# A change to a kernel

A Trainium2 kernel in raw Bass. Each change is traced through the code before it is run; then its result is given, and at the end why.

## The inputs

From the reference program:

~~~python
D_MODEL = 1024
BATCH = 1
SEQ = 512
DEPTH = 2
EPS = 1e-6
NEG_INF = -1e30
FORCED_SCORE = 1e9
NSA_HEADS = 8
NSA_KV_GROUPS = 2
NSA_HEAD_DIM = 64
CMP_BLOCK = 32
CMP_STRIDE = 16
CMP_HIDDEN = 256
SEL_BLOCK = 64
SEL_TOP_N = 16
WINDOW = 512
NSA_Q_BLOCK = 64
MLA_HEADS = 8
MLA_Q_RANK = 256
MLA_KV_RANK = 128
MLA_NOPE_DIM = 64
MLA_ROPE_DIM = 32
MLA_V_DIM = 64
ROPE_THETA = 10000.0
ATTN_Q_BLOCK = 128
REL_BUCKETS = 32
REL_MAX_DIST = 128
CONV_WIDTH = 3
D_FF = 2816
N_EXPERTS = 8
TOP_K = 2
D_FF_EXPERT = 1408
MOE_ROW_BLOCK = 256
NSA_Q_W = NSA_HEADS * NSA_HEAD_DIM
NSA_KV_W = NSA_KV_GROUPS * NSA_HEAD_DIM
NSA_GATE_W = NSA_HEADS * 3
EVEN_IN_SIZES = (NSA_Q_W,) + (NSA_KV_W,) * 6 + (NSA_GATE_W, MLA_Q_RANK, MLA_KV_RANK, MLA_ROPE_DIM)
EVEN_IN_W = sum(EVEN_IN_SIZES)
MIX_OUT_W = NSA_HEADS * NSA_HEAD_DIM + MLA_HEADS * MLA_V_DIM
CHUNK = 64
SSM_WIDTH = D_MODEL // 4
SSM_GROUP = 16
SSM_GROUPS = SSM_WIDTH // SSM_GROUP
SSM_STATE = 64
GMLP_WIDTH = D_MODEL // 4
def setup_inputs(seed=0):
    out = dict(first_inputs(seed))
    for name, value in second_inputs(seed + 1).items():
        if name != "x":
            out[name + "_2"] = value
    return out
def setup_inputs(seed=0):
    import zlib
    import numpy as np
    out = dict(_drawn_inputs(seed))
    spreads = {}
    factors = {'nsa_q_norm': 7.212,
     'nsa_k_norm': 3.805,
     'nsa_cmp_pos': 2.939,
     'mla_cq_norm': 3.705,
     'mla_ckv_norm': 3.895,
     'mla_q_norm': 4.744,
     'mla_k_norm': 5.407,
     'moe_b_router': 3.222,
     'attn_norm_g_2': 3.213,
     'ssm_a_re_2': 64.0,
     'ssm_a_im_2': 38.568,
     'ssm_log_dt_2': 40.048,
     'ssm_b_re_2': 53.88,
     'ssm_b_im_2': 53.64,
     'ssm_c_re_2': 54.096,
     'ssm_c_im_2': 54.704,
     'ssm_b_glu_2': 64.0,
     'gmlp_v_g_2': 8.0,
     'gmlp_b_s_2': 7.371,
     'q_norm_g_2': 8.0,
     'k_norm_g_2': 8.0,
     'lambda_k2_2': 3.829,
     'subln_g_2': 40.933,
     'ffn_norm_g_2': 4.272,
     'conv_b_2': 4.24}
    for name, (base, spread) in spreads.items():
        noise = np.random.default_rng([zlib.crc32(name.encode()), seed]).standard_normal(out[name].shape)
        drawn = base * np.exp(spread * noise) if base else spread * noise
        out[name] = jnp.asarray(drawn.astype(out[name].dtype))
    for name, factor in factors.items():
        out[name] = (out[name] * factor).astype(out[name].dtype)
    return out
~~~

## The kernel

This version passes the check below. Parts that the changes do not touch are left out, as marked.

~~~python
import math
from contextlib import ExitStack
import numpy as np
import concourse.bass as bass
from concourse import mybir
F32 = mybir.dt.float32
F32R = mybir.dt.float32r
I32 = mybir.dt.int32
U32 = mybir.dt.uint32
ALU = mybir.AluOpType
ACT = mybir.ActivationFunctionType
P = 128
T = 512
NT = T // P
D = 1024
KD = D // P
HN, DH = 8, 64
NC = 31
QK = 96
FF = 2816
KF = FF // P
NE, FE = 8, 1408
KE = FE // P
CAP = 160
TAIL = CAP - P
SHARED = 6
VECS = 544
PER_BANK = 512 // CAP
L2 = 2
OT2 = 768
EPS = 1e-6
BIG = -1e30
BUCKETS, MAX_DIST = 32, 128
REV = T + P
BANKS = 8
# ... lines 36 to 41 left out
SLOTS = 5
SLOT = KD * 256
UNIT = SLOT // 2
UNITS = 3
ROUND = 12582912.0
TWO_PI_HI = 6.28125
TWO_PI_LO = 2 * math.pi - 6.28125
CONST = {}
# ... lines 50 to 56 left out
CONSTS = _at
EARLY = P + 2
def shape_constants():
    f = np.float32
    c = np.zeros((P, CONSTS), f)
    def put(name, a):
        at, w = CONST[name]
        a = np.asarray(a, f)
        c[:a.shape[0], at:at + w] = a
# ... lines 66 to 81 left out
    def angles(half):
        inv = f(10000.0) ** (-np.arange(half, dtype=f) / f(half))
        return (pos[:, None] * inv.astype(f)[None, :]).astype(f).T
# ... lines 85 to 96 left out
    put("iota", np.tile(np.arange(CAP), (P, 1)))
# ... lines 98 to 102 left out
    put("linit", np.tile(li, (P, 1)))
    put("omli", np.tile(1 - li, (P, 1)))
# ... lines 105 to 115 left out
def build(nc, A, out, upto=99):
    ctx = ExitStack()
    with ctx:
        def sb(name, n):
            return ctx.enter_context(nc.sbuf_tensor(name, [P, n], F32))
        x = sb("x", NT * D)[:, :].rearrange("p (t d) -> p t d", t=NT)
        turns = ExitStack()
        x_hi = turns.enter_context(nc.sbuf_tensor("x_hi", [P, KD * T], F32R))[:, :].rearrange("p (k t) -> p k t", k=KD)
# ... lines 124 to 129 left out
        scat_r = turns.enter_context(nc.sbuf_tensor("scatter_parts", [P, 6 * D], F32R))
        turns.close()
        hid_r = turns.enter_context(nc.sbuf_tensor("hid_parts", [P, 2 * KE * T], F32R))
        x_lo = turns.enter_context(nc.sbuf_tensor("x_lo", [P, KD * T], F32R))[:, :].rearrange("p (k t) -> p k t", k=KD)
        unit_r = turns.enter_context(nc.sbuf_tensor("unit_parts", [P, UNITS * 2 * UNIT], F32R))
        turns.enter_context(nc.sbuf_tensor("between", [P, 25856 - 2 * KE * T - KD * T - UNITS * 2 * UNIT], F32))
        whole = turns.enter_context(nc.sbuf_tensor("whole", [P, 2 * T], F32))
# ... lines 137 to 143 left out
        psum = [ctx.enter_context(nc.psum_tensor(f"bank{i}", [P, 512], F32)) for i in range(BANKS)]
        most_i = ctx.enter_context(nc.sbuf_tensor("most_i", [P, 1], I32))
        t5_dram = nc.dram_tensor("t5_skew", (P * HN * REV,), F32).ap()
        s5_dram = nc.dram_tensor("s5_stream", (L2 * 8 * P * S5_ROW,), F32).ap().rearrange(
            "(l j p n) -> l j p n", l=L2, j=8, p=P)
        def region(base, *dims):
            n = int(np.prod(dims))
            ap = arena[:, base:base + n]
            if len(dims) == 2:
                return ap.rearrange("p (a b) -> p a b", a=dims[0])
            return ap
        def c(name):
            at, w = CONST[name]
            return cst[:, at:at + w]
# ... lines 158 to 169 left out
        SCR = 22784
# ... lines 171 to 175 left out
        Z = region(18688, 4, T)
        X = region(18688 + 2048, 2, 16 * 62)
# ... lines 178 to 196 left out
        cacc = region(SCR + 4 * T, 2, T)
        slotT = scat_r[:, 0:2 * D].rearrange("p (e b t) -> p e b t", e=2, b=2)
        y_hi = scat_r[:, 2 * D:4 * D].rearrange("p (b d) -> p b d", b=2)
        y_lo = scat_r[:, 4 * D:6 * D].rearrange("p (b d) -> p b d", b=2)
        hid_hi = hid_r[:, 0:KE * T].rearrange("p (k t) -> p k t", k=KE)
        hid_lo = hid_r[:, KE * T:2 * KE * T].rearrange("p (k t) -> p k t", k=KE)
# ... lines 203 to 242 left out
        def small_cols(n, of=small):
            at = _s[0]
            _s[0] += n
            return small[:, at:at + n]
# ... lines 247 to 278 left out
        def s5(name):
            at, w = S5_AT[name]
            return sp_[:, at:at + w]
        made = {}
        def S(name):
            if name not in made:
                made[name] = ctx.enter_context(nc.semaphore(name))
            return made[name]
# ... lines 287 to 296 left out
        def over(key):
            return len(key) > 1 and str(key[1]).startswith("over")
        def filled_sem(key):
            return (over_filled if over(key) else bank_filled)[number[key] % BANKS], number[key] // BANKS + 1
        def bank(key):
            return psum[number[key] % BANKS]
        def wait_filled(eng, key):
            eng.wait_ge(*filled_sem(key))
            return bank(key)
        def drained_sem(key):
            return (over_drained if over(key) else bank_drained)[number[key] % BANKS]
        def wait_drained(eng, key):
            eng.wait_ge(drained_sem(key), number[key] // BANKS + 1)
        rows = []
        col = {}
        def add_rows(name, n, parts):
            col[name] = sum(r[0] for r in rows)
            rows.append((n, parts))
# ... lines 315 to 336 left out
        def row_pieces():
            at = 0
            for n, parts in rows:
                for c0, w, src in parts:
                    r = 0
                    while r < n:
                        q = (at + r) % P
                        m = min(n - r, P - q)
                        yield rowbuf[q:q + m, (at + r) // P, c0:c0 + w], src[r:r + m, :]
                        r += m
                at += n
        rows_total = 16 * len(list(row_pieces()))
        def vcol(name, i=0, n=1):
            at = col[name] + i
            return vec[:, at:at + n]
        def group(name, raws, n_rows, width, mean, gains, dst, rot=None, final=None):
            return dict(name=name, raws=raws, rows=n_rows, w=width, mean=mean, gains=gains, dst=dst, rot=rot,
                        final=final)
# ... lines 355 to 366 left out
        def groups2(l):
            g = [group(f"dq{h}", 1, P, T, "mean64", [vcol("q_norm_g_2", l)], [None], "d", qD[:, h, :])
                 for h in range(4)]
            return g + [group(f"dk{h}", 1, P, T, "mean64", [vcol("k_norm_g_2", l)], [None], "d", kD[:, h, :])
                        for h in range(4)]
        def keys_of(u, t):
            return 8 * t + 7 if u["kind"] == "cmp" else P * (t + 1)
# ... lines 374 to 407 left out
        def bias_of(u, t):
            n = keys_of(u, t)
            if u["kind"] == "cmp":
                at = T - P + NC - P * t
                return band[:, u["h"], at:at + 16 * (n - 1) + 1:16]
            if u["kind"] in ("sel", "win"):
                return band[:, u["h"], T - n:T]
            return (c("bandm") if u["kind"] == "mla" else c("bandd"))[:, T - n:T]
        NORMS = ["ev_mix", "ev_ffn", "od_mix", "od_ffn", "at0", "ff0", "at1", "ff1"]
# ... lines 417 to 421 left out
        SPLIT_NORMS = ["ev_ffn", "od_mix", "at0", "ff0", "at1", "ff1"]
# ... lines 423 to 427 left out
        def s5_nth(l, i):
            return sum(1 for k in range(8 * l + i) if k % 8 % S5_BUFS == i % S5_BUFS)
        last_down = {2: "out1", 3: "ffn1", 4: "out_od", 5: f"moe{NE - 1}", 6: "out2_0", 7: "ffn2_0",
                     8: "out2_1"}.get(upto, "ffn2_1")
        def xn_of(s, t):
            return xn4[:, t, :] if s == "od_ffn" else xn[:, t % 2, :]
# ... lines 434 to 436 left out
        def _(pe):
            def claim(key):
                n = tiles[over(key)]
                tiles[over(key)] += 1
                assert key not in number, key
                number[key] = n
                if n >= BANKS:
                    pe.wait_ge(drained_sem(key), n // BANKS)
                return psum[n % BANKS]
            def fill(ins, key):
                ins.then_inc(filled_sem(key)[0], 1)
            def chunk(*parts, over=False):
                queue, count = (over_chunks, landed_over) if over else (chunks, landed)
                slot = len(queue) % SLOTS
                count[slot] += 16 * len(parts)
                queue.append([slot, parts, None])
                pe.wait_ge((over_landed if over else slot_landed)[slot], count[slot])
                return ring[:, slot * SLOT:(slot + 1) * SLOT]
            splits = [0]
            def split_chunk(stage, *parts):
                slot = len(chunks) % SLOTS
                landed[slot] += 16 * len(parts)
                size = max(p[0] + p[1] * p[2] for p in parts)
                mine = []
                for a in range(0, size, UNIT):
                    w = min(UNIT, size - a)
                    mine.append(len(units))
                    units.append([stage, ring[:, slot * SLOT + a:slot * SLOT + a + w], (slot_landed[slot], landed[slot]),
                                  None])
                chunks.append([slot, parts, (S("units_split"), len(units))])
                return mine
            def unit(n):
                pe.wait_ge(S("units_split"), n + 1)
                return unit_buf[:, n % UNITS, 0, :], unit_buf[:, n % UNITS, 1, :]
            def matmul3(ps, a, b, start, stop):
                pe.matmul(ps, a[0], b[0], start=start, stop=False)
                pe.matmul(ps, a[0], b[1], start=False, stop=False)
                return pe.matmul(ps, a[1], b[0], start=False, stop=stop)
            def fmajor3(key, n):
                ps = claim(key)
                hi, lo = unit(n)
                for k in range(KD):
                    cut = slice(k * P, (k + 1) * P)
                    ins = matmul3(ps[:, :], (hi[:, cut], lo[:, cut]), (x_hi[:, k, :], x_lo[:, k, :]), k == 0,
                                  k == KD - 1)
                fill(ins, key)
                units[n][3] = filled_sem(key)
            def pair_chunk(stage, Wa, Wb):
                return split_chunk(stage, (0, KD, P, Wa), (KD * P, KD, P, Wb))
            def order(k0, kn, kh):
                steps_ = [(k, t) for k in range(k0, k0 + kn) for t in range(NT)]
                return steps_ if k0 + kn < kh else sorted(steps_, key=lambda s_: s_[1])
# ... lines 489 to 515 left out
            def wait_splits(n):
                splits[0] += n
                pe.wait_ge(S("tile_split"), splits[0])
            def ffn3(stage, s, Wa, Wb, Wd):
                for half in range(2):
                    for j in range(KE * half, KE * (half + 1)):
                        us = pair_chunk(stage, Wa[:, j * P:(j + 1) * P], Wb[:, j * P:(j + 1) * P])
                        for a in range(2):
                            fmajor3(("up", s, j, a), us[a])
                    tmajor3(stage, s + "_half" * (1 - half), KE, hid_hi, hid_lo, Wd[KE * half * P:KE * (half + 1) * P],
                            ready=splits[0])
                    splits[0] += KE
            def release_by(key, back=1):
                (over_chunks if over(key) else chunks)[-back][2] = filled_sem(key)
            def fmajor(key, w, width, at, m, release=False, rows_at=0, reuse=None, src=xnT, n=T):
                ps = claim(key) if reuse is None else reuse
                for k in range(KD):
                    ins = pe.matmul(ps[rows_at:rows_at + m, 0:n], w[:, k * width + at:k * width + at + m],
                                    src[:, k, :], start=k == 0, stop=k == KD - 1)
                if reuse is None:
                    fill(ins, key)
                if release:
                    release_by(key)
                return ins
# ... lines 540 to 616 left out
            def turn_mix(s, src, tiles, first):
                for t in range(NT):
                    for half in range((tiles + 3) // 4):
                        ps = claim(("mt", s, t, half))
                        for k in range(min(4, tiles - 4 * half)):
                            kk = 4 * half + k
                            ins = pe.transpose(ps[:, k * P:(k + 1) * P], src[:, t, kk * P:(kk + 1) * P], c("ident"))
                        fill(ins, ("mt", s, t, half))
                wait_splits(first + NT * ((tiles + 3) // 4))
# ... lines 626 to 647 left out
            def up_pairs(s, n_pairs, Wa, Wb, src=xnT, width=T, after_first=None):
                for j in range(n_pairs):
                    w = chunk((0, KD, P, Wa[:, j * P:(j + 1) * P]), (KD * P, KD, P, Wb[:, j * P:(j + 1) * P]),
                              over=s.startswith("over"))
                    fmajor(("up", s, j, 0), w, P, 0, P, src=src, n=width)
                    fmajor(("up", s, j, 1), w[:, KD * P:], P, 0, P, release=True, src=src, n=width)
                    if j == 0 and after_first:
                        after_first()
# ... lines 656 to 762 left out
                        ins = pe.matmul(ps[0:QK, :], mm1.w[:, k * 8 * QK + h * QK:k * 8 * QK + (h + 1) * QK],
                                        cqT[:, k, :], start=k == 0, stop=k == 1)
                    fill(ins, key)
                    if h == 7:
                        release_by(key)
                elif name[:2] == "mk":
                    h = int(name[2])
                    if h == 0:
                        wait_drained(pe, ("g1", "ckv", "raw", 0))
                        wait_drained(pe, ("kr",))
                        mm1.w = chunk((0, 1, 1024, A["mla_w_ukv"][0]))
                    ps = claim(key)
                    pe.matmul(ps[0:64, :], mm1.w[:, h * P:h * P + 64], ckvT, start=True, stop=True)
                    fill(pe.matmul(ps[64:96, :], c("ident")[64:96, 64:96], krT[64:96, :], start=True, stop=True), key)
            normed(groups1, "g1", mm1)
            wv = mm1.w[:, 0:D].rearrange("p (h d) -> p h d", h=8)[:, :, 64:128]
            for t in range(NT):
                ps = claim(("vm", t))
                fill(pe.matmul(ps[:, :], ckvT[:, t * P:(t + 1) * P], wv, start=True, stop=True), ("vm", t))
            release_by(("vm", NT - 1))
            pe.wait_ge(S("rope_done"), 16)
            wait_drained(pe, ("vm", NT - 1))
            attention("a1")
            wait_drained(pe, ("O", steps["a1"][0] + len(steps["a1"][1]) - 1))
            turn_mix("m1", otok, 8, 0)
            tmajor3("out1", "out1", KD, x_hi, x_lo, A["ev_w_out"][0])
            if upto <= 2:
                return
            norm_stage("ev_ffn")
            ffn3("ffn1", "ffn1", A["ffn_w_gate"][0], A["ffn_w_up"][0], A["ffn_w_down"][0])
            if upto <= 3:
                return
            norm_stage("od_mix")
            W = A["od_w_in"][0]
            for j in range(KD):
                us = pair_chunk("od", W[:, D + j * P:D + (j + 1) * P], W[:, 2 * D + j * P:2 * D + (j + 1) * P])
                fmajor3(("od", j, "c"), us[0])
                fmajor3(("od", j, "u"), us[1])
                if j % 2 == 1:
                    us = pair_chunk("od", W[:, (j - 1) * P:j * P], W[:, j * P:(j + 1) * P])
                    fmajor3(("od", j - 1, "b"), us[0])
                    fmajor3(("od", j, "b"), us[1])
            tmajor3("od", "out_od", KD, hid_hi, hid_lo, A["od_w_out"][0], ready=splits[0])
            splits[0] += KD
            if upto <= 4:
                return
            norm_stage("od_ffn")
            w = chunk((0, KD, 8, A["moe_w_router"][0]))
            ps = claim(("router",))
            for t in range(NT):
                for k in range(KD):
                    ins = pe.matmul(ps[:, t * 8:(t + 1) * 8], xnT[:, k, t * P:(t + 1) * P], w[:, k * 8:(k + 1) * 8],
                                    start=k == 0, stop=k == KD - 1)
            fill(ins, ("router",))
            release_by(("router",))
            ps = claim(("places",))
            pe.wait_ge(S("routed_ready"), 1)
            for t in range(NT):
                for a in range(t + 1):
                    pe.matmul(ps[:, t * 8:(t + 1) * 8], c("before" if a == t else "mean128"),
                              routed[:, a * 8:(a + 1) * 8], start=a == 0, stop=a == t)
            for t in range(NT):
                ins = pe.matmul(ps[:, 32:40], c("mean128"), routed[:, t * 8:(t + 1) * 8], start=t == 0,
                                stop=t == NT - 1)
            fill(ins, ("places",))
            def gather(e):
                pe.wait_ge(S("onehot_ready"), e + 1)
                for k0 in range(0, KD, PER_BANK):
                    ps = claim(("xg", e, k0))
                    for k in range(k0, min(KD, k0 + PER_BANK)):
                        for t in range(NT):
                            ins = pe.matmul(ps[:, (k - k0) * CAP:(k - k0 + 1) * CAP], xn4[:, t, k * P:(k + 1) * P],
                                            onehot[:, t, :], start=t == 0, stop=t == NT - 1)
                    fill(ins, ("xg", e, k0))
                for b, w in ((0, P), (1, TAIL)):
                    ps = claim(("oh", e, b))
                    for t in range(NT):
                        ins = pe.transpose(ps[0:w, t * P:(t + 1) * P], onehot[:, t, b * P:b * P + w], c("ident"))
                    fill(ins, ("oh", e, b))
            def turn_y(e, half):
                if half:
                    wait_drained(pe, ("yt", e, 2 * PER_BANK))
                else:
                    wait_drained(pe, ("yt", e, PER_BANK))
                for b, w in ((0, P), (1, TAIL)):
                    ps = claim(("yb", e, half, b))
                    for q in range(4):
                        ins = pe.transpose(ps[0:w, q * P:(q + 1) * P], yT[:, 4 * half + q, b * P:b * P + w],
                                           c("ident"))
                    fill(ins, ("yb", e, half, b))
            def scatter(e):
                for half in range(2):
                    for b in range(2):
                        wait_drained(pe, ("yb", e, half, b))
                wait_drained(pe, ("oh", e, 1))
                for n in range(2):
                    for t in range(NT):
                        ps = claim(("dn", f"moe{e}", n, t))
                        for b, w in ((0, P), (1, TAIL)):
                            for part in (y_hi, y_lo):
                                ins = pe.matmul(ps[:, :], slotT[0:w, e % 2, b, t * P:(t + 1) * P],
                                                part[0:w, b, n * 512:(n + 1) * 512],
                                                start=b == 0 and part is y_hi, stop=b == 1 and part is y_lo)
                        fill(ins, ("dn", f"moe{e}", n, t))
            def turn_s5(q):
                pe.wait_ge(S("s5_wide_ready"), q + 1)
                for i in range(4):
                    ps = claim(("s5x", q, i))
                    for k in range(4):
                        ins = pe.transpose(ps[:, k * P:(k + 1) * P],
                                           s5_wide[:, i // 2, (i % 2) * T + k * P:(i % 2) * T + (k + 1) * P], c("ident"))
                    fill(ins, ("s5x", q, i))
            gather(0)
            for e in range(NE):
                wait_drained(pe, ("xg", e, 2 * PER_BANK))
                up_pairs(f"moe{e}", KE, A["moe_w_gate"][0, e], A["moe_w_up"][0, e], xg, CAP,
                         (lambda e=e: turn_y(e - 1, 1)) if e else None)
                if e:
                    scatter(e - 1)
                if e + 1 < NE:
                    gather(e + 1)
                wait_drained(pe, ("up", f"moe{e}", KE - 1, 1))
                for m0 in range(0, KD, PER_BANK):
                    ps = claim(("yt", e, m0))
                    for m in range(m0, min(KD, m0 + PER_BANK)):
                        w = chunk((0, KE, P, A["moe_w_down"][0, e][:, m * P:(m + 1) * P]))
                        for k in range(KE):
                            ins = pe.matmul(ps[:, (m - m0) * CAP:(m - m0 + 1) * CAP], w[:, k * P:(k + 1) * P],
                                            hidE[:, k, :], start=k == 0, stop=k == KE - 1)
                        if m + 1 < min(KD, m0 + PER_BANK):
                            used[0] += 1
                            ins.then_inc(S("rows_used"), 1)
                            chunks[-1][2] = (S("rows_used"), used[0])
                    fill(ins, ("yt", e, m0))
                    release_by(("yt", e, m0))
                turn_y(e, 0)
                if e < S5_ROUNDS:
                    turn_s5(e)
            turn_y(NE - 1, 1)
            scatter(NE - 1)
            before_over.append(len(chunks))
            n_tokens = pe.value_load(most_i[0:1, 0:1], min_val=0, max_val=T)
            with pe.If(n_tokens > CAP):
                for i in range(BANKS):
                    n = tiles[False] - 1 - i
                    pe.wait_ge(bank_drained[n % BANKS], n // BANKS + 1)
                for e in range(NE):
                    up_pairs(f"over{e}", KE, A["moe_w_gate"][0, e], A["moe_w_up"][0, e])
                    wait_drained(pe, ("up", f"over{e}", KE - 1, 1))
                    tmajor(f"over{e}", KE, lambda k, e=e: hid[:, 11 * (e % 2) + k, :], A["moe_w_down"][0, e])
                for t in range(NT):
                    wait_drained(pe, ("dn", f"over{NE - 1}", 1, t))
            if upto <= 5:
                return
            for l in range(L2):
                norm_stage(f"at{l}")
                W = A["w_in_2"][l]
                us = pair_chunk(f"in{l}", W[:, 0:P], W[:, P:2 * P])
                fmajor3(("u", l, 0), us[0])
                fmajor3(("u", l, 1), us[1])
                tmajor3(f"in{l}", f"ugv{l}", KD, x_hi, x_lo, W, c0=256, halves=1)
                tmajor3(f"in{l}", f"vd{l}", KD, x_hi, x_lo, W, c0=1792, halves=1)
                s5_loads.append((len(chunks), l, 0, 1))
                ps = claim(("wt", l))
                pe.wait_ge(S("wn_ready"), l + 1)
                for h in range(4):
                    ins = pe.transpose(ps[:, h * P:(h + 1) * P], wn[:, h, :], c("ident"))
                fill(ins, ("wt", l))
                def mm2(g, l=l, W=W):
                    h = int(g["name"][2])
                    at = 768 if g["name"][1] == "q" else 1280
                    if h % 2 == 0:
                        mm2.us = pair_chunk(f"qk{l}", W[:, at + h * P:at + (h + 1) * P],
                                            W[:, at + (h + 1) * P:at + (h + 2) * P])
                    fmajor3((f"g2_{l}", g["name"], "raw", 0), mm2.us[h % 2])
                normed(groups2(l), f"g2_{l}", mm2)
                s5_loads.append((len(chunks), l, 1, 8))
                def spatial_gate():
                    wait_drained(pe, ("wt", l))
                    for t in range(NT):
                        ps = claim(("sgu", l, t))
                        pe.wait_ge(S("vn_ready"), NT * l + t + 1)
                        for h in range(4):
                            ins = pe.matmul(ps[:, h * 64:(h + 1) * 64], wT[:, h, :], vn[:, t, h * 64:(h + 1) * 64],
                                            start=True, stop=True)
                        fill(ins, ("sgu", l, t))
                def state_in(i):
                    n = 8 * l + i
                    pe.wait_ge(s5_landed[i % S5_BUFS], 32 * (s5_nth(l, i) + 1))
                    for m in range(3):
                        ps = claim(("bu", l, i, m))
                        fill(pe.matmul(ps[:, :], s5_mats[i % S5_BUFS][:, m, :], uT[:, i // 4, :], start=True, stop=True),
                             ("bu", l, i, m))
                def state_out(i):
                    ps = claim(("yp", l, i))
                    pe.wait_ge(S("out_parts_ready"), 8 * l + i + 1)
                    for m in range(3):
                        ins = pe.matmul(ps[:, :], s5_mats[i % S5_BUFS][:, 5 - m, :], out_parts[m], start=m == 0,
                                        stop=m == 2)
                    fill(ins, ("yp", l, i))
# ... lines 963 to 996 left out
        def _(sp):
            for t in range(NT):
                sp.dma_start(x[:, t, :], A["x"][0, t * P:(t + 1) * P, :]).then_inc(x_in[t], 16)
            def load(queue, n, sems):
                slot, parts, _ = queue[n]
                if n >= SLOTS:
                    sp.wait_ge(*queue[n - SLOTS][2])
                for part in parts:
                    at, kn, w, src = part[:4]
                    pitch = part[4] if len(part) > 4 else w
                    base = slot * SLOT + at
                    if pitch == w:
# ... lines 1009 to 1049 left out
        def _(act):
            n_link = [0]
            def link(ins):
                n_link[0] += 1
                ins.then_inc(S("act_chain"), 1)
                act.wait_ge(S("act_chain"), n_link[0])
            def drain(ins, key):
                ins.then_inc(drained_sem(key), 1)
# ... lines 1058 to 1064 left out
            def ln_exp_table():
                act.preload_act_table_set("natural_log_exp_and_others")
# ... lines 1067 to 1071 left out
                def scaled(t):
                    act.activation(xn_of(s, t), x[:, t, :], ACT.Copy, scale=rstd[:, t:t + 1])\
                       .then_inc(S("xn_scaled"), 1)
# ... lines 1075 to 1092 left out
            def round_tile(dst):
                src = whole[:, rounded[0] % 2, :]
                if len(dst.shape) == 3:
                    n = dst.shape[1]
                    src = src[:, 0:n * P].rearrange("p (k q) -> p k q", k=n)
                rounded[0] += 1
                act.activation(dst, src, ACT.Copy).then_inc(S("tile_rounded"), 1)
            def round_input(s, t):
                for half in range(2):
                    wait_drained(act, ("nt", s, t, half))
                    round_tile(x_hi[:, 4 * half:4 * half + 4, t * P:(t + 1) * P])
# ... lines 1104 to 1154 left out
            def turn_mix(s, tiles, first):
                for t in range(NT):
                    for half in range((tiles + 3) // 4):
                        wait_drained(act, ("mt", s, t, half))
                        n = min(4, tiles - 4 * half)
                        k0 = first + 4 * half
                        round_tile(x_hi[:, k0:k0 + n, t * P:(t + 1) * P])
# ... lines 1162 to 1210 left out
            def silu_pairs(s, n_pairs, buf=sg, width=T, after_first=None, first=0):
                for j in range(first, first + n_pairs):
                    n = pair[0]
                    pair[0] += 1
                    key = ("up", s, j, 0)
                    if n >= 2:
                        wait_drained(act, pair_keys[n - 2])
                    pair_keys.append(("up", s, j, 1))
                    ps = wait_filled(act, key)
                    drain(act.activation(buf[:, n % 2, :], ps[:, 0:width], ACT.Silu), key)
                    if j == 0 and after_first:
                        after_first()
# ... lines 1223 to 1232 left out
            def round_od(j):
                for i in (j - 2, j - 1):
                    wait_drained(act, ("od", i, "b"))
                    round_tile(hid_hi[:, i, :])
# ... lines 1237 to 1259 left out
            def gather(e):
                for k0 in range(0, KD, PER_BANK):
                    ps = wait_filled(act, ("xg", e, k0))
                    for k in range(k0, min(KD, k0 + PER_BANK)):
                        ins = act.activation(xg[:, k, :], ps[:, (k - k0) * CAP:(k - k0 + 1) * CAP], ACT.Copy,
                                             scale=vcol("od_ffn_norm", k))
                    drain(ins, ("xg", e, k0))
                if e >= 2:
                    wait_filled(act, ("dn", f"moe{e - 2}", 1, NT - 1))
                for b, w in ((0, P), (1, TAIL)):
                    ps = wait_filled(act, ("oh", e, b))
                    drain(act.activation(slotT[0:w, e % 2, b, :], ps[0:w, :], ACT.Copy), ("oh", e, b))
            def turn_y(e, half):
                for b, w in ((0, P), (1, TAIL)):
                    ps = wait_filled(act, ("yb", e, half, b))
                    act.activation(y_hi[0:w, b, half * 512:(half + 1) * 512], ps[0:w, :], ACT.Copy)\
                       .then_inc(S("y_rounded"), 1)
            def turn_s5(q):
                if q:
                    act.wait_ge(S(f"mats_stored{(q - 1) // 2}"), 16 * ((q - 1) % 2 + 1))
                for i in range(4):
                    key = ("s5x", q, i)
                    ps = wait_filled(act, key)
                    drain(act.activation(s5_turned[:, 4 * (i % 2):4 * (i % 2) + 4, (i // 2) * P:(i // 2 + 1) * P],
                                         ps[:, :].rearrange("p (a b) -> p a b", a=4), ACT.Copy,
                                         scale=-1.0 if q % 2 else 1.0), key)
# ... lines 1286 to 1337 left out
                          ("glu", l, m))
                ln_exp_table()
                attention(f"a2_{l}", 8 * S5_STEPS - 3)
                j_last = steps[f"a2_{l}"][0] + len(steps[f"a2_{l}"][1]) - 1
                wait_drained(act, ("O", j_last))
                for t in range(NT):
                    for h in range(4):
                        ins = act.activation(sub_t[:, t, h * P:(h + 1) * P], ot2[:, t, 256 + h * P:256 + (h + 1) * P],
                                             ACT.Square, accum_out=sub_s[:, 4 * t + h:4 * t + h + 1])
                link(ins)
                link(act.activation(sub_l, sub_s, ACT.Ln, scale=1.0 / P, bias=c("eps")))
                act.activation(sub_r, sub_l, ACT.Exp, scale=-0.5).then_inc(S("sub_rms"), 1)
                for m in range(2):
                    act.wait_ge(S("y_copied"), 2 * l + m + 1)
                    round_tile(x_hi[:, m, :])
                turn_mix(f"m2_{l}", 6, 2)
                if upto <= 6 + 2 * l:
                    return
                norm_stage(f"ff{l}")
                for half in range(2):
                    a0, a1 = KE * half, KE * (half + 1)
                    for j in range(a0, a1 + 2):
                        if j < a1:
                            n = KF * l + j
                            for a in range(2):
                                ps = wait_filled(act, ("up", f"ffn2_{l}", j, a))
                                if n >= 2:
                                    act.wait_ge(S("gated"), n - 1)
                                f = 22 * a + j
                                act.activation(acc[:, 2 * a + n % 2, :], ps[:, :], ACT.Identity,
                                               scale=vcol("conv_w_2", 132 * l + 88 + f),
                                               bias=vcol("conv_b_2", 44 * l + f)).then_inc(S("tap2_done"), 1)
                        if a0 < j <= a1:
                            n = KF * l + j - 1
                            wait_drained(act, ("up", f"ffn2_{l}", j - 1, 0))
                            act.activation(gg[:, n % 2, :], acc[:, n % 2, :], ACT.Gelu_apprx_tanh)\
                               .then_inc(S("gelu_done"), 1)
                        if j >= a0 + 2:
                            act.wait_ge(S("gated"), KF * l + j - 1)
                            round_tile(hid_hi[:, (j - 2) % KE, :])
                if upto <= 7 + 2 * l:
                    return
        @block.gpsimd
        def _(pool):
            pool.memset(rowbuf, 0.0).then_inc(S("rowbuf_clear"), 1)
            rope_n = [0]
            split_n = [0]
            def split(stage, most=None):
                while split_n[0] < len(units) and units[split_n[0]][0] == stage and most != 0:
                    n = split_n[0]
                    split_n[0] += 1
                    most = None if most is None else most - 1
                    _, raw, loaded, _ = units[n]
                    pool.wait_ge(*loaded)
                    if n >= UNITS:
                        pool.wait_ge(*units[n - UNITS][3])
                    w = raw.shape[1]
                    hi, lo = unit_buf[:, n % UNITS, 0, 0:w], unit_buf[:, n % UNITS, 1, 0:w]
                    pool.tensor_scalar(hi, raw, 1.0, 1.0, ALU.mult, ALU.mult).then_inc(S("units_rounded"), 1)
                    pool.wait_ge(S("units_rounded"), n + 1)
                    pool.tensor_tensor(lo, raw, hi.bitcast(F32), ALU.subtract).then_inc(S("units_split"), 1)
            def rotary(groups, tag, every=None):
                for i, g in enumerate(groups):
                    if every and i % 2 == 0:
                        every(i)
                    if g["rot"]:
                        n = rope_n[0]
                        rope_n[0] += 1
                        r = g["rows"]
                        a, b = (rp, rq) if g["rot"] == "m" else (rp2, rq2)
                        wait_drained(pool, (tag, g["name"], "raw", 0))
                        if n >= 2:
                            pool.wait_ge(S("rope_done"), n - 1)
                        pool.tensor_tensor(b[0:r, n % 2, :], a[0:r, n % 2, :], c("cos" + g["rot"])[0:r, :], ALU.mult)\
                            .then_inc(S("cos_done"), 1)
            pool.wait_ge(S("tables_in"), 16)
            rotary(groups1, "g1")
            wait_filled(pool, ("mt", "m1", NT - 1, 1))
            split("out1")
            if upto <= 2:
                return
            pool.dma_start(log_dt, A["ssm_log_dt_2"].rearrange("(a l) g -> a (l g)", a=1).broadcast_to([P, L2 * 16]))\
                .then_inc(S("log_dt_in"), 16)
            split("ffn1")
            split("od")
            if upto <= 4:
                return
            pool.dma_start(brt, A["moe_b_router"].broadcast_to([P, 8])).then_inc(S("router_bias_in"), 16)
            n_link = [0]
            def link(ins):
                n_link[0] += 1
                ins.then_inc(S("pool_chain"), 1)
                pool.wait_ge(S("pool_chain"), n_link[0])
            tt = lambda o, a, b, op: link(pool.tensor_tensor(o, a, b, op))
            wait_filled(pool, ("dn", "out_od", 1, NT - 1))
            for l in range(L2):
                for m, name in enumerate(("ssm_b_re_2", "ssm_b_im_2")):
                    pool.dma_start(s5_b[:, l, P * m:P * (m + 1)].rearrange("p (j c) -> p j c", j=8),
                                   A[name][l].rearrange("(j g) p c -> (g p) j c", g=2)).then_inc(S("s5_in"), 16)
                for m, name in enumerate(("ssm_c_re_2", "ssm_c_im_2")):
                    pool.dma_start(s5_c[:, l, P * m:P * (m + 1)].rearrange("p (a c) -> p a c", a=2),
                                   A[name][l].rearrange("(a g) h p -> (g h) a p", a=2)).then_inc(S("s5_in"), 16)
            pool.wait_ge(S("s5_in"), 16 * 4 * L2)
            pool.wait_ge(S("s5_factors"), 1)
            b3 = lambda ap: ap.rearrange("p (j c) -> p j c", j=8)
            for q in range(S5_ROUNDS):
                l = q // 2
                if q:
                    wait_filled(pool, ("s5x", q - 1, 3))
                if q % 2 == 0:
                    bre, bim = b3(s5_b[:, l, 0:P]), b3(s5_b[:, l, P:2 * P])
                    xre, xim, tb = b3(s5("Bx")[:, 0:P]), b3(s5("Bx")[:, P:2 * P]), b3(s5("tb"))
                    fr = s5("fr")[:, 8 * l:8 * l + 8].unsqueeze(2).broadcast_to([P, 8, 16])
                    fi = s5("fi")[:, 8 * l:8 * l + 8].unsqueeze(2).broadcast_to([P, 8, 16])
                    tt(xre, bre, fr, ALU.mult)
                    tt(tb, bim, fi, ALU.mult)
                    tt(xre, xre, tb, ALU.subtract)
                    tt(xim, bre, fi, ALU.mult)
                    tt(tb, bim, fr, ALU.mult)
                    tt(xim, xim, tb, ALU.add)
                    for m, bx in enumerate((xre, xim)):
                        for j in range(8):
                            ins = pool.tensor_tensor(
                                s5_wide[:, m, j * P:(j + 1) * P].rearrange("p (g c) -> p g c", g=8),
                                bx[:, j, :].unsqueeze(1).broadcast_to([P, 8, 16]),
                                c("maskb")[:, 8 * j:8 * j + 8].unsqueeze(2).broadcast_to([P, 8, 16]), ALU.mult)
                else:
                    for m in range(2):
                        for a in range(2):
                            cc = s5_c[:, l, P * m + 64 * a:P * m + 64 * a + 64]
                            ins = pool.tensor_tensor(
                                s5_wide[:, m, a * 512:(a + 1) * 512].rearrange("p (g c) -> p g c", g=8),
                                cc.unsqueeze(1).broadcast_to([P, 8, 64]),
                                c("maskc").unsqueeze(2).broadcast_to([P, 8, 64]), ALU.mult)
                ins.then_inc(S("s5_wide_ready"), 1)
                wait_drained(pool, ("s5x", q, 3))
                first, second, third = (s5_turned[:, :, m * P:(m + 1) * P] for m in range(3))
                if q % 2 == 0:
                    tt(third, first, second, ALU.add)
                else:
                    tt(third, second, first, ALU.subtract)
                at = S5_TABS + S5_MATS * (q % 2)
                pool.dma_start(s5_dram[l, :, :, at:at + S5_MATS].rearrange("j p n -> p j n"), s5_turned)\
                    .then_inc(S(f"mats_stored{l}"), 16)
            for l in range(L2):
                pool.wait_ge(S(f"mats_stored{l}"), 16 * 2)
            level = lambda name, k: s5(name)[:, 16 * k:16 * k + 16]
            link(pool.tensor_copy(level("wr", 0), s5("cos")))
            link(pool.tensor_copy(level("wi", 0), s5("sin")))
            for k in range(8):
                wr, wi, vr, vi = level("wr", k), level("wi", k), s5("vr"), s5("vi")
                tt(vr, wr, wr, ALU.mult)
                tt(vi, wi, wi, ALU.mult)
                tt(level("wr", k + 1), vr, vi, ALU.subtract)
                tt(vr, wr, wi, ALU.mult)
                link(pool.tensor_scalar(level("wi", k + 1), vr, 2.0, None, ALU.mult))
            for l in range(L2):
                for half in range(2):
                    if l or half:
                        pool.wait_ge(S(f"tabs_stored{(2 * l + half - 1) // 2}"), 48 * ((2 * l + half - 1) % 2 + 1))
                    at = 8 * l + 4 * half
                    link(pool.memset(tab_cos[:, :, 0:1], 1.0))
                    link(pool.memset(tab_sin[:, :, 0:1], 0.0))
                    for k in range(9):
                        n = 1 << k
                        wr = level("wr", k)[:, at:at + 4].unsqueeze(2).broadcast_to([P, 4, n])
                        wi = level("wi", k)[:, at:at + 4].unsqueeze(2).broadcast_to([P, 4, n])
                        ta, tb = (tab_tmp[:, a, 0:4 * n].rearrange("p (j n) -> p j n", j=4) for a in range(2))
                        pool.tensor_tensor(ta, tab_sin[:, :, 0:n], wi, ALU.mult)
                        pool.tensor_tensor(tb, tab_sin[:, :, 0:n], wr, ALU.mult)
                        pool.tensor_tensor(tab_cos[:, :, n:2 * n], tab_cos[:, :, 0:n], wr, ALU.mult)
                        tt(tab_sin[:, :, n:2 * n], tab_cos[:, :, 0:n], wi, ALU.mult)
                        pool.tensor_tensor(tab_cos[:, :, n:2 * n], tab_cos[:, :, n:2 * n], ta, ALU.subtract)
                        tt(tab_sin[:, :, n:2 * n], tab_sin[:, :, n:2 * n], tb, ALU.add)
                    tt(tab_dif, tab_sin, tab_cos, ALU.subtract)
                    tt(tab_sum, tab_sin, tab_cos, ALU.add)
                    for m, tab in enumerate((tab_cos, tab_dif, tab_sum)):
                        pool.dma_start(s5_dram[l, 4 * half:4 * half + 4, :, m * T:(m + 1) * T]
                                       .rearrange("j p n -> p j n"), tab).then_inc(S(f"tabs_stored{l}"), 16)
            pool.wait_ge(S(f"tabs_stored{L2 - 1}"), 16 * 6)
            if upto <= 5:
                return
            for l in range(L2):
                pool.dma_start(wn, A["gmlp_w_s_2"][l].rearrange("h i j -> i h j")).then_inc(S("gmlp_in"), 16)
                pool.dma_start(vgain, A["gmlp_v_g_2"][l:l + 1, :].broadcast_to([P, 256])).then_inc(S("gmlp_in"), 16)
                for i, name in enumerate(("lambda_q1_2", "lambda_k1_2", "lambda_q2_2", "lambda_k2_2")):
                    pool.dma_start(lamrow[:, i, :], A[name][l:l + 1, :].broadcast_to([P, 64])).then_inc(S("gmlp_in"), 16)
                pool.dma_start(subg, A["subln_g_2"][l:l + 1, :].broadcast_to([P, P])).then_inc(S("gmlp_in"), 16)
                pool.wait_ge(S("gmlp_in"), 16 * 7 * (l + 1))
                pool.memset(wn[0:64, :, 64:128], 0.0).then_inc(S("wn_ready"), 1)
                if l == 0:
# ... lines 1529 to 1552 left out
        def _(dve):
            n_link = [0]
            def link(ins):
                n_link[0] += 1
                ins.then_inc(S("dve_chain"), 1)
                dve.wait_ge(S("dve_chain"), n_link[0])
            def drain(ins, key):
                ins.then_inc(drained_sem(key), 1)
# ... lines 1561 to 1570 left out
            def next_whole(hi, lo):
                n = made_n[0]
                made_n[0] += 1
                waiting.append((n, hi, lo))
                return whole[:, n % 2, :]
            def rests(keep):
                while len(waiting) > keep:
                    n, hi, lo = waiting.pop(0)
                    src = whole[:, n % 2, :]
                    if len(hi.shape) == 3:
                        k = hi.shape[1]
                        src = src[:, 0:k * P].rearrange("p (k q) -> p k q", k=k)
                    dve.wait_ge(S("tile_rounded"), n + 1)
                    dve.tensor_tensor(lo, src, hi.bitcast(F32), ALU.subtract).then_inc(S("tile_split"), 1)
                    dve.wait_ge(S("tile_split"), n + 1)
# ... lines 1586 to 1670 left out
            def add_down(s, weight=None):
                for n in range(2):
                    for t in range(NT):
                        key = ("dn", s, n, t)
                        ps = wait_filled(dve, key)
                        xs = x[:, t, n * 512:(n + 1) * 512]
                        if weight is None:
                            drain(dve.tensor_tensor(xs, ps[:, :], xs, ALU.add), key)
                        else:
                            drain(dve.scalar_tensor_tensor(out=xs, in0=ps[:, :], scalar=weight(t), in1=xs,
                                                           op0=ALU.mult, op1=ALU.add), key)
            def turn_mix(s, tiles, first):
                for t in range(NT):
                    for half in range((tiles + 3) // 4):
                        key = ("mt", s, t, half)
                        n = min(4, tiles - 4 * half)
                        where = (slice(None), slice(first + 4 * half, first + 4 * half + n), slice(t * P, (t + 1) * P))
                        ps = wait_filled(dve, key)
                        drain(dve.tensor_copy(next_whole(x_hi[where], x_lo[where])[:, 0:n * P], ps[:, 0:n * P]), key)
                        rests(1)
                rests(0)
# ... lines 1692 to 1710 left out
            def gate1(u, t):
                if u["kind"] == "mla":
                    return None
                at = t * 24 + u["h"] * 3 + u["b"]
                return gat[:, at:at + 1]
# ... lines 1716 to 1722 left out
            def gated_pairs(s, n_pairs, at, dst=hid, buf=sg, width=T, after_first=None, split=False, first=0):
                for j in range(first, first + n_pairs):
                    n = pair[0]
                    pair[0] += 1
                    wait_drained(dve, ("up", s, j, 0))
                    key = ("up", s, j, 1)
                    ps = wait_filled(dve, key)
                    o = next_whole(hid_hi[:, j % KE, :], hid_lo[:, j % KE, :]) if split else dst[:, at + j, :]
                    drain(dve.tensor_tensor(o, ps[:, 0:width], buf[:, n % 2, :], ALU.mult), key)
                    if j == 0 and after_first:
                        after_first()
# ... lines 1734 to 1777 left out
                dve.tensor_tensor(fi, fi, t0, ALU.mult).then_inc(S("s5_factors"), 1)
# ... lines 1779 to 1846 left out
            def one_hot(e):
                if e:
                    wait_filled(dve, ("oh", e - 1, 1))
                for t in range(NT):
                    ins = dve.tensor_scalar(onehot[:, t, :], c("iota"), slot_of[:, t * 8 + e:t * 8 + e + 1], None,
                                            ALU.is_equal)
                ins.then_inc(S("onehot_ready"), 1)
            def split_y(e, half):
                for b, w in ((0, P), (1, TAIL)):
                    n = 4 * e + 2 * half + b
                    dve.wait_ge(S("y_rounded"), n + 1)
                    key = ("yb", e, half, b)
                    ps = wait_filled(dve, key)
                    cols = slice(half * 512, (half + 1) * 512)
                    drain(dve.tensor_tensor(y_lo[0:w, b, cols], ps[0:w, :], y_hi[0:w, b, cols].bitcast(F32),
                                            ALU.subtract), key)
            one_hot(0)
# ... lines 1864 to 1885 left out
            def add_y(l, j):
                key = ("yp", l, j)
                a = j // 4
                ps = wait_filled(dve, key)
                if j % 4 == 0:
                    drain(dve.scalar_tensor_tensor(out=yg[:, a, :], in0=uT[:, a, :],
                                                   scalar=vcol("ssm_d_2", 2 * l + a), in1=ps[:, :],
                                                   op0=ALU.mult, op1=ALU.add), key)
                else:
                    wait_drained(dve, ("yp", l, j - 1))
                    drain(dve.tensor_tensor(yg[:, a, :], yg[:, a, :], ps[:, :], ALU.add), key)
            for l in range(L2):
# ... lines 1898 to 1905 left out
                def turn_in(i):
                    n = 8 * l + i
                    tabs = s5_tabs[i % S5_BUFS]
                    if n:
                        dve.wait_ge(S("scan_done"), n)
                    for part, m, tab in ((0, 2, 0), (1, 1, 1), (2, 0, 2)):
                        key = ("bu", l, i, m)
                        ps = wait_filled(dve, key)
                        drain(dve.tensor_tensor(turned[part], ps[:, :], tabs[:, tab, :], ALU.mult), key)
                def scan(i):
                    n = 8 * l + i
                    rb = s5("r")[:, n:n + 1].broadcast_to([P, T])
                    if n:
                        dve.wait_ge(S("out_parts_ready"), n)
                        dve.wait_ge(S("z_sum_ready"), n)
                    dve.wait_ge(S("bu_turned"), 2 * n + 1)
                    dve.tensor_tensor_scan(z_re, rb, turned[1], 0.0, ALU.mult, ALU.add)
                    dve.wait_ge(S("bu_turned"), 2 * n + 2)
                    dve.tensor_tensor_scan(z_im, rb, turned[2], 0.0, ALU.mult, ALU.add).then_inc(S("scan_done"), 1)
                def turn_out(i):
                    n = 8 * l + i
                    tabs = s5_tabs[i % S5_BUFS]
                    dve.wait_ge(S("scan_done"), n + 1)
                    if i:
                        wait_filled(dve, ("yp", l, i - 1))
                    dve.tensor_tensor(out_parts[1], z_re, tabs[:, 1, :], ALU.mult)
                    dve.tensor_tensor(out_parts[2], z_im, tabs[:, 2, :], ALU.mult)
                    dve.wait_ge(S("z_sum_ready"), n + 1)
                    dve.tensor_tensor(out_parts[0], z_sum, tabs[:, 0, :], ALU.mult).then_inc(S("out_parts_ready"), 1)
# ... lines 1935 to 2010 left out
_INS = [
# ... lines 2012 to 2019 left out
def kernel(**inputs):
# ... lines 2021 to 2027 left out
    for name, a in named:
        arrays[f"in_{name}"] = a
        A[name] = nc.dram_tensor(f"in_{name}", a.shape, mybir.dt.from_np(a.dtype), kind="ExternalInput").ap()
    out = nc.dram_tensor("out_x", (1, T, D), F32, kind="ExternalOutput").ap()
# ... lines 2032 to 2035 left out
~~~

## The check

Each version is built for the chip and then run in the instruction-level simulator with its race detector on. The run must end, and the outputs must be finite and agree with the reference within bounds. A version can fail by a data race, a semaphore race, a deadlock, NaN or inf, wrong values, a read of memory that it has not written, or a refusal by the build. The simulator fills memory that was never written with NaN and refuses most reads of bytes that still belong to an earlier tile.

## Change 1, to the kernel above

~~~diff
--- before.py
+++ after.py
@@ -855,13 +855,15 @@
                     for b in range(2):
                         wait_drained(pe, ("yb", e, half, b))
                 wait_drained(pe, ("oh", e, 1))
+                if e == 0:
+                    pe.wait_ge(S("tails_clear"), 6)
                 for n in range(2):
                     for t in range(NT):
                         ps = claim(("dn", f"moe{e}", n, t))
-                        for b, w in ((0, P), (1, TAIL)):
+                        for b in range(2):
                             for part in (y_hi, y_lo):
-                                ins = pe.matmul(ps[:, :], slotT[0:w, e % 2, b, t * P:(t + 1) * P],
-                                                part[0:w, b, n * 512:(n + 1) * 512],
+                                ins = pe.matmul(ps[:, :], slotT[:, e % 2, b, t * P:(t + 1) * P],
+                                                part[:, b, n * 512:(n + 1) * 512],
                                                 start=b == 0 and part is y_hi, stop=b == 1 and part is y_lo)
                         fill(ins, ("dn", f"moe{e}", n, t))
             def turn_s5(q):
@@ -1430,6 +1432,11 @@
                 pool.wait_ge(S("pool_chain"), n_link[0])
             tt = lambda o, a, b, op: link(pool.tensor_tensor(o, a, b, op))
             wait_filled(pool, ("dn", "out_od", 1, NT - 1))
+            for r0, r1 in ((TAIL, 64), (64, P)):
+                pool.memset(slotT[r0:r1, :, 1, :].bitcast(F32), 0.0).then_inc(S("tails_clear"), 1)
+                for part in (y_hi, y_lo):
+                    pool.memset(part[r0:r1, 1, :].bitcast(F32), 0.0).then_inc(S("tails_clear"), 1)
+                pool.wait_ge(S("tails_clear"), 3 * (r1 // 64))
             for l in range(L2):
                 for m, name in enumerate(("ssm_b_re_2", "ssm_b_im_2")):
                     pool.dma_start(s5_b[:, l, P * m:P * (m + 1)].rearrange("p (j c) -> p j c", j=8),
~~~

### Trace

1. Hunks.
 - Hunk 1, PE `scatter(e)`: for e = 0 it adds `pe.wait_ge(S("tails_clear"), 6)`. Both b trips now use all 128 partitions of `slotT[:, e % 2, b, ...]` and `part[:, b, ...]`. Before, b = 1 used partitions 0:32 (TAIL = 160 - 128 = 32).
 - Hunk 2, Pool: after the wait on `("dn", "out_od", 1, NT - 1)`, it adds six memsets of partitions 32:64 and 64:128 of the b = 1 blocks of `slotT`, `y_hi` and `y_lo`, six increments of `tails_clear`, and two waits by Pool itself.

2. Which bytes does the new matmul read? `slotT` is `scat_r[:, 0:2048]` split as e = 2, b = 2, t = 512. For e even, b = 1 it is columns 512:1024; for e odd, columns 1536:2048. `y_hi` is 2048:4096, so b = 1 is 3072:4096; `y_lo` b = 1 is 5120:6144. The memset of `slotT[r0:r1, :, 1, :]` covers both e parities, 2 x 512 columns. `part[r0:r1, 1, :]` covers all 1024 columns of each y part. Partitions 32:64 plus 64:128 make 32:128. The rest, 0:32, is written by ACT in `gather(e)` through `slotT[0:w, e % 2, b, :]`, by ACT in `turn_y` through `y_hi[0:w, b, ...]`, and by DVE in `split_y`. With b = 0, w = P, so all 128 partitions were already written. Every byte of the wide read has a named writer.

3. Are the numbers right? The added products are 0 x 0 on 96 partitions. No later writer of `slotT`, `y_hi` or `y_lo` in the expert loop goes above partition 31 in the b = 1 blocks, so the zeros last from e = 0 to e = 7, and one wait at e = 0 is enough. The sum equals the 32-row contraction. The flags are unchanged: start on (b 0, y_hi), stop on (b 1, y_lo).

4. Semaphore counts. First trip r1 = 64: three increments, and Pool waits for `3 * (64 // 64)` = 3. Second trip r1 = 128: three more, wait for 6. PE waits for 6, the full total, so no subset of the increments can satisfy it. All increments come from Pool and the name appears nowhere else in the printed lines. At the wait for 3 only three increments have been issued.

5. Can PE hang on 6? Pool reaches the memsets after filling of `("dn", "out_od", 1, 3)`, which PE issues well before `gather(0)`. Nothing between that wait and the last memset depends on PE. PE reaches `turn_s5(0)` before `scatter(0)`, waiting for `s5_wide_ready` 1; Pool raises that after the memsets, the S5 loads and `s5_factors`, none of which waits for `scatter(0)`. There is no cycle.

6. Legality of the memsets. Start 32 with 32 partitions and start 64 with 64 partitions are allowed spans, and the split avoids a 96-partition span from 32. The target is SBUF, which Pool may write. Innermost runs are contiguous fp32. `.bitcast(F32)` on a sliced float32r view is already used for `hi` and `y_hi` as reads. Here it is a write, so a float32r matmul reads words stored by an instruction whose output type is fp32. Would the build demand a rounding producer? The Trainium skill does not say that it does, and zero is exact in any rounding. This remains an open risk without a printed line behind it.

7. Legality of the matmul: contraction 128, output 128 x 512 fp32 in one bank, both operands starting at partition 0. The b = 0 trip had exactly this form. Reading 128 rows where 32 were read costs no extra column time and alters no PSUM region.

8. Do the early memsets destroy data that is still live? `turns.close()` means that `hid_parts` shares bytes with `scatter_parts`; `x_lo`, `unit_parts` and `whole` lie beyond it. The last reader of `hid_hi`/`hid_lo` and the units is PE's `tmajor3("od", "out_od", ...)`, whose last fill Pool waits for. MATMULs complete in program order, so all earlier PE reads are over. `whole` is read by ACT (`round_tile`) and DVE (`rests`); PE's readiness by `tile_split` follows the DVE subtraction, which itself waits for `tile_rounded`. Those reads therefore precede the fill too. Pool's own writes to `unit_buf` raised `units_split`, which PE waited for, so Pool against Pool is ordered through PE.

9. What is written into the same columns after the fill of out_od and before `scatter(0)`? `xn4`, `onehot`, `xg`, `hidE` and `yT` are all live beside `slotT` or the y parts in the old code, so they cannot share their columns. `xnT` is read by `over0`'s `up_pairs` after all scatters, so it must survive them and is disjoint. `s5_b`, `s5_c`, `s5_wide` and `s5_turned` are in use across the expert rounds beside `slotT` and the y parts. Short-lived scratch of `norm_stage("od_ffn")` is in left-out lines; if it shared columns 512:1024 or 3072:4096, for instance, a race would follow, but no printed line places it there.

10. Does the wider PE read meet a later writer? At e = 7, `scatter(7)` is followed by stages that reuse `hid_r`, `x_lo` and `unit_buf`. Those buffers are full 128-partition views. A write to a b = 1 column would already have hit partitions 0:32, which the old scatter read. The new rows need the same ordering, not a new one. The over branch writes `hid` after PE's fills, again in full columns.

11. WAR inside the loop: ACT rewrites `slotT[0:32, e % 2, 1]` only after `wait_filled(("dn", moe{e-2}, 1, 3))`. `y_hi` is rewritten for (e, 0) after the fill of `yb` for e, which PE issues after `scatter(e - 1)`. Both fills imply that the wide matmuls finished. The memset rows are disjoint in partition from ACT's first writes to rows 0:32, so they need no mutual order.

12. The Pool neighbours are the s5 DMAs, issued after the wait for 6; the memsets do not touch their targets by the liveness of step 9. Space: no new buffer. One more semaphore name; the full count cannot be formed from the printed lines.

13. Weighing. Coverage, counts, ordering and numerics close. The riskiest new access is the Pool write into `scatter_parts` long before ACT's old first write; `wait_filled(pool, ("dn", "out_od", 1, NT - 1))` closes it against the odd-layer buffers, and `pe.wait_ge(S("tails_clear"), 6)` closes it against the wide read. What remains is hidden scratch aliasing and a possible build rule on float32r producers. The forecast is that the version will pass.

Verdict before the run: it passes the check (chance of passing: 75 in 100).

### Result

The version passed the check.

## Why change 1 passed

A near version failed with a data race:

~~~text
RaceCondition: Serialization hazard (Pool instruction with Q7 core 0 writing SBUF partitions 32-47 then Pool instruction with Q7 core 2 writing SBUF partitions 32-47): the earlier instruction is Pool instruction #243 and engine Pool is only synchronized with Pool instructions through #239 when the current instruction issues; two Q7 cores both reading, or both writing, the same 16 SBUF partitions at the same time can corrupt data and hang the Pool engine (seen on trn2 hardware). Make the Pool engine wait for the earlier instruction's completion before it issues the current one.
Earlier instruction:
[cut]
~~~

From that version to this one:

~~~diff
--- before.py
+++ after.py
@@ -1437,4 +1437,5 @@
                 for part in (y_hi, y_lo):
                     pool.memset(part[r0:r1, 1, :].bitcast(F32), 0.0).then_inc(S("tails_clear"), 1)
+                pool.wait_ge(S("tails_clear"), 3 * (r1 // 64))
             for l in range(L2):
                 for m, name in enumerate(("ssm_b_re_2", "ssm_b_im_2")):
~~~

The new rows are cleared, the counts reach 6, and PE waits before its first wide read. The fragile place is Pool against itself. Q7 cores are counted from the operand's start partition, so a memset of `slotT[r0:r1, ...]` with r0 = 32 has core 0 writing 32-47, while an instruction starting at 0 has core 2 there. The Trainium skill's GPSIMD page says that consecutive Pool instructions are no barrier between cores. The message supplies the rule for this case: two cores writing the same 16 partitions need a completion wait, with no mention of equal addresses.

`pool.wait_ge(S("tails_clear"), 3 * (r1 // 64))` supplies it: 3 after the first trip, 6 after the second, before `tt(xre, bre, fr, ALU.mult)`. Without it, #243 was still unsynchronized, the known point being #239. The later instruction is likely that `tt`; its id is cut off. The waits on `s5_in` and `s5_factors` do not cover the memsets. PE's wait for 6 comes in `scatter(0)`, too late to order Pool before that `tt`.

On the way in, earlier `split` writes start at 0, but PE waited for `units_split` before the `out_od` fill that Pool waits for. The second trip's cores write 64-127, apart from the first trip's 32-63.

On a chip. No chip run of this version is shown, and a pass in the simulator leaves that open.

The trace in hindsight. The forecast was right. Steps 2 to 5 and 8 decided most of it: coverage, six increments, no cycle, and old readers finished. The real risk was missed, though: step 12 says "The Pool neighbours are the s5 DMAs" and stops there, never reaching the first compute instruction after them, `tt(xre, bre, fr, ALU.mult)` from partition 0. Step 4 counted Pool's own waits without saying what they protect, and step 13 named another riskiest access. Steps 6 and 9 left doubts about a float32r producer rule and scratch in left-out lines; the pass settles both for the build and the simulator. Step 12 left the semaphore total open, and the build accepted it.

To carry over. When a change adds a Pool compute instruction whose operand starts at another partition than its neighbours', map each Q7 core from the start partition and look for a Pool completion wait before the next Pool compute instruction that puts a different core on the same 16 partitions, even if the buffers differ and DMAs stand between.
